# A change to a kernel

A Trainium2 kernel in Tile. Each change is traced through the code before it is run; then its result is given, and at the end why.

## The inputs

From the reference program:

~~~python
D_MODEL = 1024
BATCH = 1
SEQ = 512
DEPTH = 2
N_A_LAYERS = DEPTH // 2
N_B_LAYERS = DEPTH - N_A_LAYERS
Q_BLOCK = 128
NEG_INF = -1e30
NORM_EPS = 1e-6
NSA_HEADS = 16
NSA_GROUPS = 4
NSA_HPG = NSA_HEADS // NSA_GROUPS
NSA_DH = 64
CMP_BLOCK = 32
CMP_STRIDE = 16
CMP_HIDDEN = 256
SLC_BLOCK = 64
SLC_TOP = 16
WINDOW = 512
FORCE_SCORE = 1e4
NSA_IN_WIDTH = NSA_HEADS * NSA_DH + 6 * NSA_GROUPS * NSA_DH + 3 * NSA_HEADS
MLA_HEADS = 8
QK_NOPE = 128
QK_ROPE = 64
MLA_V = 128
Q_LORA = 384
KV_LORA = 256
ROPE_THETA = 10000.0
FFN_HIDDEN = -(-8 * D_MODEL // (3 * 256)) * 256
kernel_name = 'yoco_nsa_mla_hybrid'
_gather_bg = jax.vmap(jax.vmap(lambda src, idx: src[idx]))
~~~

The reference program's inputs, by name, type and shape:

~~~text
x: float32 [1, 512, 1024]
a_attn_norm: float32 [1, 1024]
a_w_in: float32 [1, 1024, 2608]
a_q_norm: float32 [1, 64]
a_kcmp_norm: float32 [1, 64]
a_kslc_norm: float32 [1, 64]
a_kwin_norm: float32 [1, 64]
a_cmp_pos_k: float32 [1, 32, 64]
a_cmp_pos_v: float32 [1, 32, 64]
a_cmp_k_w1: float32 [1, 2048, 256]
a_cmp_k_b1: float32 [1, 256]
a_cmp_k_w2: float32 [1, 256, 64]
a_cmp_v_w1: float32 [1, 2048, 256]
a_cmp_v_b1: float32 [1, 256]
a_cmp_v_w2: float32 [1, 256, 64]
a_w_out: float32 [1, 1024, 1024]
kv_norm: float32 [1024]
kv_w_a: float32 [1024, 320]
kv_c_norm: float32 [256]
kv_w_b: float32 [256, 2048]
kv_k_norm: float32 [192]
b_attn_norm: float32 [1, 1024]
b_w_q_a: float32 [1, 1024, 384]
b_q_a_norm: float32 [1, 384]
b_w_q_b: float32 [1, 384, 1536]
b_q_norm: float32 [1, 192]
b_w_out: float32 [1, 1024, 1024]
ffn_norm: float32 [2, 1024]
ffn_w_gate_up: float32 [2, 1024, 5632]
ffn_w_down: float32 [2, 2816, 1024]
~~~

## The kernel

This version passes the check below. Parts that the changes do not touch are left out, as marked.

~~~python
from contextlib import ExitStack
import numpy as np
import concourse.bass as bass
import concourse.tile as tile
from concourse import mybir
F32 = mybir.dt.float32
F32R = mybir.dt.float32r
AF = mybir.ActivationFunctionType
ALU = mybir.AluOpType
PSUM = bass.MemoryType.PSUM
P = 128
T = 512
NT = T // P
D = 1024
NC = D // P
EPS = 1e-6
HEADS = 16
GROUPS = 4
DH = 64
MH = 8
NOPE = 128
ROPE = 64
# ... lines 23 to 26 left out
BIG = 1e33
VECS = [("at", 8), ("f0", 8), ("f1", 8), ("kv", 8), ("ba", 8), ("kvc", 2), ("qa", 3), ("kn", 1), ("qn", 1),
        ("q", 1), ("ks", 1), ("kw", 1), ("kc", 1), ("rowok", 1), ("pos_k", 16), ("pos_v", 16)]
# ... lines 30 to 36 stand in the diff
        self.pool = pool
        self.raws = []
        self.pieces = []
        self.n_dma = self.n_high = self.n_low = self.n_take = 0
# ... lines 41 to 47 stand in the diff
        return len(self.raws) - 1
    def piece(self, key, r, k0, nk, c0, n):
        self.pieces.append((key, r, k0, nk, c0, n))
    def _dma(self):
        ap, nk, n, gain, eng = self.raws[self.n_dma]
        t = self.pool.tile([P, WRAW], F32, tag="wraw", name="wraw", bufs=3)
# ... lines 54 to 57 left out
    def _high(self):
        nc = self.nc
        key, r, k0, nk, c0, n = self.pieces[self.n_high]
        gain = self.raws[r][3]
# ... lines 62 to 68 stand in the diff
        else:
            for k in range(nk):
                nc.scalar.activation(hv[:, k], src[:, k], AF.Copy, scale=gain[:, k0 + k:k0 + k + 1])
        self.high[self.n_high] = (src, hv)
        self.n_high += 1
    def _low(self):
        nc = self.nc
# ... lines 76 to 82 stand in the diff
            e.tensor_tensor(lv, src, hv.bitcast(F32), op=ALU.subtract)
        else:
            for k in range(nk):
                nc.vector.scalar_tensor_tensor(lv[:, k], src[:, k], gain[:, k0 + k:k0 + k + 1], hv[:, k].bitcast(F32),
                                               op0=ALU.mult, op1=ALU.subtract)
# ... lines 88 to 96 left out
    def look(self, high, low):
        last = len(self.pieces)
        while self.n_high < min(self.n_take + high, last):
# ... lines 100 to 106 stand in the diff
        self.look(1 + high, 1 + low)
        r = self.pieces[i][1]
        while self.n_dma <= min(r + self.dma_ahead, len(self.raws) - 1):
            self._dma()
        self.n_take += 1
        return self.conv.pop(i)
# ... lines 113 to 121 left out
def in_order(entries):
    out, pos = [], 0
    for lag, f in entries:
        out.append((pos + lag, f))
        if lag == 0:
            pos += 1
    return [f for _, f in sorted(out, key=lambda e: e[0])]
def merge(a, b):
# ... lines 130 to 142 stand in the diff
        self.W = Weights(tc, self.wp)
    def run(self):
        self.consts()
        self.plan()
        self.nsa()
# ... lines 148 to 156 stand in the diff
    def xT(self, d):
        return self.xTs[d // 4][:, d % 4]
    def new_xhl(self):
        self.xH = self.main.tile([P, NC, T], F32R, tag="xh", name="xH")
        self.xL = self.main.tile([P, NC, T], F32R, tag="xl", name="xL")
    def mm(self, out, lhsT, rhs, start, stop):
        self.nc.tensor.matmul(out, lhsT, rhs, start=start, stop=stop)
    def mm3(self, out, lh, ll, rh, rl, start, stop):
        self.mm(out, lh, rh, start, False)
        self.mm(out, lh, rl, False, False)
        self.mm(out, ll, rh, False, stop)
    def split(self, hi, lo, src, scale=None):
# ... lines 169 to 180 left out
    def consts(self):
        nc, a = self.nc, self.a
        tmp = self.main.tile([P, T], F32, tag="ssq", name="idtmp")[:, :P]
        nc.gpsimd.memset(tmp, 0.0)
        nc.gpsimd.affine_select(out=tmp, in_=tmp, compare_op=ALU.not_equal, fill=1.0,
                                base=0, pattern=[[-1, P]], channel_multiplier=1)
# ... lines 187 to 193 stand in the diff
        nc.vector.memset(self.ones, 1.0)
        warm = self.cst.tile([P, 1], F32, name="warm")
        nc.scalar.activation(warm, self.ones[:, :1], AF.Exp)
        nv = sum(n for _, n in VECS)
        self.vec = self.cst.tile([P, nv], F32, name="vec")
# ... lines 199 to 202 left out
            self.v[name] = self.vec[:, o:o + n]
            o += n
    def more_consts(self):
# ... lines 206 to 212 stand in the diff
        self.gk = []
        for nm in ("ks", "kw", "kc"):
            g = self.cst.tile([P, 1], F32, name="gq" + nm)
            nc.vector.tensor_scalar(g, v[nm], v["q"], -(DH ** -0.5), op0=ALU.mult, op1=ALU.mult)
            self.gk.append(g)
        self.g_qn = self.cst.tile([P, 1], F32, name="g_qn")
# ... lines 219 to 227 stand in the diff
        def kcols(key, w_, K, c0, n, eng="dve", ks=2, gain=None, step=4):
            for k0 in range(0, K, step):
                nk = min(step, K - k0)
                r = W.raw(w_, k0, nk, c0, n, gain, eng)
                for k in range(0, nk, ks):
                    W.piece(key, r, k, min(ks, nk - k), 0, n)
        for u in self.LEAD + sum(self.FILL1, ()):
            if u in self.UNITS:
                c0, n, eng = self.UNITS[u]
# ... lines 237 to 246 stand in the diff
                for up in range(2):
                    kcols(f"gu{layer}", wg, NC, FF * up + 256 * jp, 256)
            for dp in range(D // 256):
                kcols(f"dn{layer}", wd, NFC, 256 * dp, 256)
        ffn(0)
        wka, wqa = a["kv_w_a"], a["b_w_q_a"][0]
        for k0, nk in ((0, 3), (3, 3), (6, 2)):
# ... lines 254 to 256 left out
        for k0, nk in ((0, 3), (3, 3), (6, 2)):
# ... lines 258 to 260 left out
        wkb, wqb, wbo = a["kv_w_b"], a["b_w_q_b"][0], a["b_w_out"][0]
        def up(key, w_, nk, n, p, eng):
            r = W.raw(w_, 0, nk, n * p, n, None, eng)
            for k in range(nk):
                W.piece(f"{key}{p}", r, k, 1, 0, n)
        def out(q, d0, d1, eng):
            for dd in range(d0, d1):
                kcols(f"bo{q}", wbo[512 * q:512 * q + 512], 4, 256 * dd, 256, eng)
        for key, p in (("kb", 0), ("qb", 0), ("kb", 1), ("qb", 1), ("qb", 2), ("kb", 2), ("qb", 3)):
# ... lines 270 to 276 stand in the diff
        self.ssq = self.main.tile([P, T], F32, name="ssq", tag="ssq")
    def finish_chunk(self, d, tmp, gain=None, tag=("qu", 2)):
        nc = self.nc
        x = self.xT(d)
        self.split(self.xH[:, d], self.xL[:, d], x, None if gain is None else gain[:, d:d + 1])
        if d == 0:
            nc.scalar.activation(self.ssq, x, AF.Square)
        else:
            sq = tmp.tile([P, T], F32, tag=tag[0], name="sq", bufs=tag[1])
            nc.scalar.activation(sq, x, AF.Square)
            nc.gpsimd.tensor_tensor(self.ssq, self.ssq, sq, op=ALU.add)
# ... lines 288 to 294 stand in the diff
        ms = tmp.tile([P, NT], F32, tag="ms", name="ms")
        self.mm(ps, self.ones, self.ssq, True, True)
        self.diagonals(ms, ps, [slice(t * P, (t + 1) * P) for t in range(NT)])
        nc.vector.tensor_scalar(ms, ms, 1.0 / D, EPS, op0=ALU.mult, op1=ALU.add)
# ... lines 299 to 301 left out
    def nsa(self):
        with ExitStack() as ctx:
            kp = self.pool(ctx, "nsa_keep")
            self.kn = [kp.tile([P, NT, 256], F32, name=f"kn{br}") for br in range(2)]
            self.V = kp.tile([P, 2, NT, GROUPS, P], F32R, name="V")
            self.sg = kp.tile([P, NT, 48], F32, name="sg")
# ... lines 308 to 324 stand in the diff
        ss = tmp.tile([P, 8], F32, tag="hss", name="hss", bufs=4)
        def squares():
            nc.scalar.activation(dst, v, AF.Square)
        def factors():
            nc.vector.tensor_reduce(ss, dst, axis=mybir.AxisListType.X, op=ALU.add)
# ... lines 330 to 335 left out
        def scaled():
            nc.vector.tensor_tensor(dst, v, ss.unsqueeze(2).to_broadcast([P, 8, DH]), op=ALU.mult)
        return squares, factors, scaled
    def keys_feat(self, ps, br, g, nb):
        nc = self.nc
        c = 32 * br
# ... lines 342 to 349 stand in the diff
        nc.vector.scalar_tensor_tensor(kl[:, c:], tr[:DH], gk, kh[:DH, c:].bitcast(F32),
                                       op0=ALU.mult, op1=ALU.subtract)
        if br:
# ... lines 353 to 359 stand in the diff
        tok = slice(i * P, (i + 1) * P)
        st = {"tiles": []}
        def head(h):
            if h == 0:
                st["sums"] = sb.tile([P, 4], F32, tag="sums", name="sums", bufs=4)
                st["mins"] = sb.tile([P, 8], F32, tag="mins", name="mins", bufs=4)
                if br:
                    st["c"] = sb.tile([P, 4, 32], F32, tag="sc", name="sc", bufs=2)
                    st["cm"] = sb.tile([P, 4], F32, tag="cm", name="cm", bufs=2)
                    st["cc"] = sb.tile([P, 4], F32, tag="cc", name="cc", bufs=2)
            kh, kl = self.kts[br, g]
            slope = 2.0 ** (-8.0 * (4 * g + h + 1) / HEADS)
            q = self.qs[:, 4 * g + h, tok]
# ... lines 373 to 379 stand in the diff
            m = 3e38
            parts = [(S[0][:, c0:c0 + w], 0, w)] if len(S) == 1 else [(S[0][:, c0:c0 + 256], 0, 256),
                                                                    (S[1][:, :w - 256], 256, w)]
            for j, (src, lo, hi) in enumerate(parts):
# ... lines 384 to 391 left out
            nc.scalar.activation(sp[:, :w], sp[:, :w], AF.Exp, bias=m, scale=-1.0,
                                 accum_out=st["sums"][:, h:h + 1])
            st["tiles"].append(sp)
            if h > 1:
                normed(h - 2)
# ... lines 397 to 409 stand in the diff
            nc.vector.tensor_reduce(cc, c, axis=mybir.AxisListType.X, op=ALU.add)
            nc.vector.reciprocal(cc, cc)
# ... lines 412 to 419 stand in the diff
        nc = self.nc
# ... lines 421 to 483 stand in the diff
        for n in range(len(steps) + 1):
            a = score(*steps[n]) if n < len(steps) else []
            body, end = value(*prev) if prev else ([], [])
            weave(merge(a, tail + body), fills[n])
            tail = end
            prev = steps[n] if n < len(steps) else None
        for f in tail + fills[len(steps) + 1]:
            f()
    def nsa_sel(self, ctx):
        nc, a, W = self.nc, self.a, self.W
# ... lines 494 to 501 stand in the diff
        for c in range(NC):
            xc.append(self.new_sp())
            nc.sync.dma_start(xc[c], x[:, c])
            if c % 2 == 0:
                W.prefetch(c // 2 + 1, min(c // 2 + 1, 2))
# ... lines 507 to 513 stand in the diff
        blk = cbuf[:, :1024].rearrange("p (s m g j) -> p s m g j", s=2, m=4, g=GROUPS)
        kc2 = cbuf[:, 1024:].rearrange("p (g f r d) -> p g f r d", f=2, g=GROUPS, r=2)
        kcT = cbuf[:, 1024:].rearrange("p (g j) -> p g j", g=GROUPS)
        nc.gpsimd.memset(cbuf[:, :1024].rearrange("p (m j) -> p m j", j=32)[:, :, 31:32], 0.0)
        rs = {}
        cur = {}
# ... lines 520 to 526 left out
            st = ps.tile([P, T], F32, tag="pt", name="rowst", bufs=2)
# ... lines 528 to 546 left out
        def banks(u, b):
            if u == "q0":
                return [ps.tile([P, T], F32, tag="S", name="acc", bufs=2) for _ in range(2)]
            if u == "vwg" and b == 0:
                return [ps.tile([P, T], F32, tag="acc", name="acc", bufs=3),
                        ps.tile([P, T], F32, tag="pv", name="acc", bufs=1)]
            return [ps.tile([P, T], F32, tag="acc", name="acc", bufs=3) for _ in range(2)]
        def projection(u):
            st = {}
            def product(k, b, t):
                if k == 0 and b == 0 and t == 0:
                    st["banks"] = banks(u, b)
                if b == 0 and t == 0:
                    st["w"] = W.take(u)
                wh, wl = st["w"]
                o = st["banks"][b][:, t * 256:t * 256 + 256]
                if u in ("kc", "vc"):
                    tok = slice(256 * b + t, 256 * b + t + 255, 2)
                else:
                    tok = slice((2 * b + t) * P, (2 * b + t + 1) * P)
                for kk in range(2):
                    c = 2 * k + kk
                    self.mm3(o, self.xH[:, c, tok], self.xL[:, c, tok], wh[:, kk], wl[:, kk],
                             c == 0 and t == 0, c == NC - 1 and t == 1)
# ... lines 571 to 592 left out
                st["w2"] = w = sb.tile([P, 2, 4, 2, DH], F32R, tag="qhl", name="qhl", bufs=1)
                self.split(w[:, :, :, 0], w[:, :, :, 1], st["u"][b].rearrange("p (t h) d -> p t h d", t=2))
            def q_feat(b, hp):
                tr = ps.tile([P, 2, 2, P], F32R, tag="pt", name="trq", bufs=2)
                for h in range(2):
                    for t in range(2):
                        nc.tensor.transpose(tr[:, h, t], st["w2"][:, t, 2 * hp + h].rearrange("p r d -> p (r d)"),
                                            self.identr)
# ... lines 601 to 634 left out
        def compression(kv):
# ... lines 636 to 640 left out
                tr = ps.tile([P, 2, 256], F32, tag="pt", name="trc", bufs=2)
# ... lines 642 to 652 left out
            def halves(k):
                self.split(blkHL[:, k % 2, 0], blkHL[:, k % 2, 1], blk[:, k % 2].rearrange("p m g j -> p m (g j)"))
            def product(k, j):
                if k == 0 and j == 0:
                    st["acc"] = ps.tile([P, T], F32, tag="acc", name="accm", bufs=3)
                wh, wl = W.take("w1" + kv)
                for kk in range(2):
                    m = 4 * k + 2 * j + kk
                    self.mm3(st["acc"][:, :256], blkHL[:, k % 2, 0, m % 4], blkHL[:, k % 2, 1, m % 4],
                             wh[:, kk], wl[:, kk], m == 0, m == 15)
# ... lines 663 to 665 left out
                nc.vector.tensor_tensor(z, st["acc"][:, :256], st["b1"], op=ALU.add)
# ... lines 667 to 678 left out
                tr = ps.tile([P, T], F32, tag="acc", name="trh", bufs=3)
# ... lines 680 to 696 left out
            def k_feat():
                tr = ps.tile([P, T], F32, tag="acc", name="trkc", bufs=3)
                nc.tensor.transpose(tr[:, :P], st["kn"].rearrange("p r d -> p (r d)"), self.ident)
                nc.scalar.activation(self.KcH, tr[:, :P], AF.Copy, scale=self.gk[2])
                nc.vector.scalar_tensor_tensor(self.KcL, tr[:DH, :P], self.gk[2][:DH],
                                               self.KcH[:DH].bitcast(F32), op0=ALU.mult, op1=ALU.subtract)
            def v_out():
                o = ps.tile([P, T], F32, tag="acc", name="cmpo", bufs=3)
                for g in range(GROUPS):
# ... lines 706 to 712 stand in the diff
                out += [(0, lambda k=k, j=j: product(k, j)) for j in range(2)]
                if k < 2:
                    out += [(-0.95, lambda k=k: prepare(k + 2)), (1, lambda k=k: halves(k + 2))]
            out += [(-0.9, gelu_a), (0.1, gelu_b), (1.1, gelu_c), (2.1, hidden)]
            if kv == "k":
                return out + [(4.1, k_out), (5.1, k_factor), (6.1, k_scaled), (7.1, k_feat)]
            return out + [(4.1, v_out)]
        def work(units, extra=()):
            out = sum([compression(u[2:]) if u in ("w1k", "w1v") else projection(u) for u in units], [])
            return in_order(out + list(extra))
# ... lines 723 to 789 stand in the diff
        with ExitStack() as ctx:
            sb = self.pool(ctx, f"ffn{layer}_sb")
            ps = self.pool(ctx, f"ffn{layer}_ps", PSUM)
# ... lines 793 to 795 left out
            key = f"gu{layer}"
            acc = None
# ... lines 798 to 804 left out
            for jp in range(NFC // 2):
                acc = [[ps.tile([P, T], F32, tag="acc", name="acc", bufs=6) for _ in range(2)] for _ in range(2)]
                for up in range(2):
                    for pc in range(4):
                        wh, wl = W.take(key)
                        for j in range(2):
                            cs = slice(j * P, (j + 1) * P)
# ... lines 812 to 826 left out
            key = f"dn{layer}"
            if not last:
                self.begin_stage()
                for dp in range(NC // 2):
                    acc = [ps.tile([P, T], F32, tag="acc", name="dacc", bufs=6) for _ in range(2)]
                    for pc in range(NFC // 2):
                        wh, wl = W.take(key)
                        for j in range(2):
                            cs = slice(j * P, (j + 1) * P)
# ... lines 836 to 843 left out
            else:
                for dp in range(NC // 2):
                    acc = [ps.tile([P, T], F32, tag="acc", name="dacc", bufs=6) for _ in range(2)]
# ... lines 847 to 867 left out
        self.M0 = self.main.tile([P, T], F32, tag="dist", name="M0")
# ... lines 869 to 893 left out
    def mla_attn(self, sb, ps):
        nc, W = self.nc, self.W
        BANKS = {"S": 2, "pt": 2, "pv": 1, "acc": 3}
# ... lines 897 to 903 left out
        low = {}
# ... lines 905 to 909 left out
            def product(c, t):
                if c == 0:
                    st[t] = bank(tags[t], "acc")
                if t == 0:
                    st["w"] = W.take(key)
                wh, wl = st["w"]
                self.mm3(st[t][:, :width], self.xH[:, c, tok(t)], self.xL[:, c, tok(t)], wh[:, 0], wl[:, 0],
                         c == 0, c == NC - 1)
# ... lines 918 to 923 left out
                junk = sb.tile([P, T], F32R, tag="ph", name="lsq", bufs=2)
# ... lines 925 to 972 left out
        pc = {}
        def tokens(part):
            if "tok" not in low:
                low["tok"] = self.main.tile([P, NC * T], F32, tag="xl", name="tok_buf")
# ... lines 977 to 986 left out
            def product(t, k):
                if t == 0:
                    st["w"].append(W.take(f"kb{p}"))
                    if k == 0:
                        V[p] = [sb.tile([P, 2, NT, P], F32R, tag="V" + x, name="V" + x, bufs=2) for x in "HL"]
                if k == 0:
                    st[t] = bank("acc", "kacc")
                wh, wl = st["w"][k]
                self.mm3(st[t], ckH[:, k, tok(t)], ckL[:, k, tok(t)], wh[:, 0], wl[:, 0], k == 0, k == 1)
# ... lines 996 to 1012 left out
                    nc.gpsimd.tensor_scalar(tokens("kp")[:, t, h], kpe[:, t].unsqueeze(1).to_broadcast([P, 2, ROPE]),
                                            ss[:, h:h + 1], 1.0, op0=ALU.mult, op1=ALU.mult)
# ... lines 1015 to 1022 left out
            def product(t, k):
                if t == 0:
                    st["w"].append(W.take(f"qb{p}", *((1, 0) if k == 2 else ())))
                if k == 0:
                    st[t] = bank("acc", "qacc")
                wh, wl = st["w"][k]
                self.mm3(st[t][:, :384], qaH[:, k, tok(t)], qaL[:, k, tok(t)], wh[:, 0], wl[:, 0], k == 0, k == 2)
                if t == NT - 1:
                    W.look(min(k, 1), 1 if k else 0)
# ... lines 1032 to 1062 left out
                    nc.tensor.transpose(tr[:, tok(t)], src.rearrange("p r d -> p (r d)") if part == "kp" else src, self.ident)
# ... lines 1064 to 1090 left out
        def keys_feat(h):
            return feature_major("kn", h) + feature_major("kp", h)
        def queries_feat(p):
            return feature_major("qn", 2 * p) + feature_major("qn", 2 * p + 1) + feature_major("qp", 2 * p)
        sps = {}
        def score_pieces(h):
            st = {}
            def block(n):
                d, i = hd[h], QORDER[n]
                w = P * (i + 1)
                nk = max(256, w)
                hf = slice(64 * (h % 2), 64 * (h % 2) + 64)
                S = bank("S", "S")
                So = S[:, :nk]
                self.mm(So, d["qnH"][:, tok(i)], d["knH"][:, :nk], True, False)
                self.mm(So, d["qnH"][:, tok(i)], d["knL"][:, :nk], False, False)
                self.mm(So, d["qnL"][:, tok(i)], d["knH"][:, :nk], False, False)
                self.mm(So, d["qp"][:, tok(i)], d["kpH"][:, :nk], False, False)
                self.mm(So, d["qp"][hf, tok(i)], d["kpL"][hf, :nk], False, True)
                big = i >= 2
                sp = sb.tile([P, T if big else 256], F32, tag="spA" if big else "spB", name="sp", bufs=4)
                m = sb.tile([P, 2], F32, tag="st", name="st", bufs=6)
                nc.vector.tensor_tensor_reduce(out=sp[:, :w], in0=S[:, :w], in1=self.M0[:, T - w:], op0=ALU.add,
                                               op1=ALU.min, scale=1.0, scalar=3e38, accum_out=m[:, 0:1])
                nc.scalar.activation(sp[:, :w], sp[:, :w], AF.Exp, bias=m[:, 0:1], scale=-1.0, accum_out=m[:, 1:2])
                sps[h, i] = sp
                st[n] = m
                if n:
                    normed(n - 1)
            def normed(n):
                i = QORDER[n]
                sp, r = sps[h, i][:, :P * (i + 1)], st[n][:, 1:2]
                nc.vector.reciprocal(r, r)
                nc.gpsimd.tensor_scalar(sp, sp, r, 1.0, op0=ALU.mult, op1=ALU.mult)
            return [lambda n=n: block(n) for n in range(NT)] + [lambda: normed(NT - 1)]
# ... lines 1126 to 1128 left out
        def value_pieces(h):
            st = {}
            def transposed(b):
                pt = bank("pt", "pt")
# ... lines 1133 to 1137 left out
                else:
                    ph, pl = [sb.tile([P, T], F32R, tag="p" + x, name="p" + x, bufs=2) for x in "hl"]
                    st[b] = pt[:, c:], ph[:, c:], pl[:, c:], (ph[:, c:], pl[:, c:])
                nc.scalar.copy(st[b][1], st[b][0])
            def low_part(b):
                src, ph, pl, _ = st[b]
                nc.vector.tensor_tensor(pl, src, ph.bitcast(F32), op=ALU.subtract)
            def product(b):
                if b == 0:
                    st["pv"] = bank("pv", "pv")
                ph, pl = st[b][3]
                VH, VL = [v[:, h % 2, b] for v in V[h // 2]]
                o = st["pv"][:, min(b * P, T - 256):]
                self.mm(o, VH, ph, b == 0, False)
                self.mm(o, VL, ph, False, False)
                self.mm(o, VH, pl, False, b == NT - 1)
# ... lines 1154 to 1157 left out
            def low_out():
                oh, ol = oT[h // 2]
                nc.vector.tensor_tensor(ol[:, h % 2], st["pv"], oh[:, h % 2].bitcast(F32), op=ALU.subtract)
            body = [lambda: transposed(0)]
            for b in range(NT):
                if b + 1 < NT:
                    body.append(lambda b=b: (low_part(b), transposed(b + 1)))
                else:
                    body.append(lambda b=b: low_part(b))
                body.append(lambda b=b: product(b))
# ... lines 1168 to 1174 stand in the diff
        lead += down("qa", QL, QL, ("S", "S", "acc", "acc"), q_parts, self.v["qa"], 4)
        for f in in_order(lead + keys(0)[:0]):
            f()
        for f in in_order(keys(0) + queries(0) + keys_feat(0) + keys_feat(1) + keys(1) + queries_feat(0)):
            f()
        fills = [[] for _ in range(MH + 2)]
        fills[0] = in_order(queries(1) + keys_feat(2))
        both = in_order(keys_feat(3) + queries_feat(1) + queries(2))
        fills[1], fills[2] = both[:len(both) // 2 + 4], both[len(both) // 2 + 4:]
        fills[3] = in_order(keys(2) + queries_feat(2) + keys_feat(4) + keys_feat(5))
        fills[4] = in_order(queries(3))
        fills[5] = in_order(keys(3) + queries_feat(3) + keys_feat(6) + keys_feat(7) + o_pieces(0, 8))
        fills[6] = in_order(o_pieces(8, 20))
# ... lines 1188 to 1200 stand in the diff
    u = np.arange(T)[None, :] - (T - P)
    dist = np.where(u <= p, (p - u).astype(f), f(BIG)).astype(f)
    mask = np.where(u <= p, f(0), f(BIG)).astype(f)
# ... lines 1204 to 1209 left out
    def rows(v):
# ... lines 1211 to 1215 left out
def layouts(a):
# ... lines 1217 to 1220 left out
    src = {
# ... lines 1222 to 1228 left out
    rows = {"b1k": a["a_cmp_k_b1"][0], "b1v": a["a_cmp_v_b1"][0],
# ... lines 1230 to 1253 left out
~~~

## The check

Each version is built for the chip and then run in the instruction-level simulator with its race detector on. The run must end, and the outputs must be finite and agree with the reference within bounds. A version can fail by a data race, a semaphore race, a deadlock, NaN or inf, wrong values, a read of memory that it has not written, or a refusal by the build. The simulator fills memory that was never written with NaN and refuses most reads of bytes that still belong to an earlier tile. Tile gives a tile its slot at its first write; tiles of one tag take their slots in the order in which the code first writes them, while other ready work may be reordered; a deadlock over slots is found when the kernel is built.

## Change 1, to the kernel above

~~~diff
--- before.py
+++ after.py
@@ -30,7 +30,20 @@
 ROWS = [("b1k", 256), ("b1v", 256), ("pek", 64), ("peq", 64)]
 WRAW = 1152
 WCONV = 608
-QORDER = (3, 2, 1, 0)
+QORDER = (2, 3, 0, 1)
+MS = (3, 4, 6, 7)
+MO = [4 * d + k for kk in ((0, 1), (2,), (3,)) for d in range(4) for k in kk] + list(range(16, 32))
+E_cm = lambda nc: nc.gpsimd
+E_hl = lambda nc: nc.vector
+E_cc = lambda nc: nc.vector
+NSP = 8
+DAH = 2
+NWH = 4
+NWL = 3
+THI = 1
+TLO = 1
+OE = "pool"
+W1E = "pool"
 class Weights:
     def __init__(self, tc, pool):
         self.nc = tc.nc
@@ -41,7 +54,7 @@
         self.raw_tiles = {}
         self.high = {}
         self.conv = {}
-        self.dma_ahead = 2
+        self.dma_ahead = DAH
     def raw(self, w, k0, nk, c0, n, gain=None, eng="dve"):
         ap = w[k0 * P:(k0 + nk) * P, c0:c0 + n].rearrange("(k p) n -> p k n", p=P)
         self.raws.append((ap, nk, n, None if gain is None else gain[:, k0:k0 + nk], eng))
@@ -62,7 +75,7 @@
         while self.n_dma <= r:
             self._dma()
         src = self.raw_tiles[r][:, k0:k0 + nk, c0:c0 + n]
-        h = self.pool.tile([P, WCONV], F32R, tag="wh", name="wh", bufs=4)
+        h = self.pool.tile([P, WCONV], F32R, tag="wh", name="wh", bufs=NWH)
         hv = h[:, :nk * n].rearrange("p (k n) -> p k n", n=n)
         if gain is None:
             nc.scalar.copy(hv, src)
@@ -76,7 +89,7 @@
         key, r, k0, nk, c0, n = self.pieces[self.n_low]
         gain, eng = self.raws[r][3], self.raws[r][4]
         src, hv = self.high.pop(self.n_low)
-        l = self.pool.tile([P, WCONV], F32R, tag="wl", name="wl", bufs=3)
+        l = self.pool.tile([P, WCONV], F32R, tag="wl", name="wl", bufs=NWL)
         lv = l[:, :nk * n].rearrange("p (k n) -> p k n", n=n)
         if gain is None:
             e = nc.gpsimd if eng == "pool" else nc.vector
@@ -100,7 +113,7 @@
             self._high()
         while self.n_low < min(self.n_take + low, self.n_high):
             self._low()
-    def take(self, key, high=2, low=1):
+    def take(self, key, high=THI, low=TLO):
         i = self.n_take
         assert self.pieces[i][0] == key, (key, self.pieces[i])
         self.look(1 + min(high, 1), 1 + low)
@@ -130,13 +143,20 @@
     pos = [(1.0 * (i + 0.5) / len(a), f) for i, f in enumerate(a)]
     pos += [(0.1 + 0.9 * (i + 0.5) / len(b), f) for i, f in enumerate(b)]
     return [f for _, f in sorted(pos, key=lambda e: e[0])]
+RB = lambda g, i, br: br
+SHORT = lambda g, i, br: i < 2
+SPLIT = 2
+BANKS1 = {"S": 2, "pt": 2, "pv": 1, "acc": 3, "otmp": 1}
+BANKS2 = {"S": 3, "pt": 2, "pv": 2, "acc": 1, "otmp": 2}
+NKH = 4
+O0, O1 = 9, 24
+NP2 = 2
 class Kernel:
-    def __init__(self, ctx, tc, a, out, dbg=None):
+    def __init__(self, ctx, tc, a, out):
         self.tc = tc
         self.nc = tc.nc
         self.a = a
         self.out = out
-        self.dbg = dbg or {}
         self.cst = ctx.enter_context(tc.tile_pool(name="cst", bufs=1))
         self.main = ctx.enter_context(tc.tile_pool(name="main", bufs=1))
         self.wp = ctx.enter_context(tc.tile_pool(name="wp", bufs=1))
@@ -148,9 +168,6 @@
         self.ffn(0)
         self.mla()
         self.ffn(1)
-    def dump(self, key, ap):
-        if key in self.dbg:
-            self.nc.sync.dma_start(self.dbg[key], ap)
     def pool(self, ctx, name, space=None):
         kw = {} if space is None else {"space": space}
         return ctx.enter_context(self.tc.tile_pool(name=name, bufs=1, reuse_waits="tile", **kw))
@@ -187,7 +204,7 @@
         self.identr = self.cst.tile([P, P], F32R, name="ident")
         nc.vector.tensor_copy(self.identr, tmp)
         self.ident = self.identr.bitcast(F32)
-        self.junk = self.cst.tile([P, P], F32, name="junk")
+        self.Dc = self.cst.tile([P, NT, 32], F32, name="Dc")
         self.mhalf = self.cst.tile([P, 32], F32, name="mhalf")
         nc.vector.memset(self.mhalf, -0.5)
         self.ones = self.cst.tile([P, P], F32, name="ones")
@@ -206,7 +223,6 @@
         nc, a, v = self.nc, self.a, self.v
         self.D0 = self.main.tile([P, T], F32, tag="dist", name="D0")
         nc.scalar.dma_start(self.D0, a["c_dist"])
-        self.Dc = self.cst.tile([P, NT, 32], F32, name="Dc")
         nc.scalar.dma_start(self.Dc, a["c_cdist"])
         self.hs = self.cst.tile([P, GROUPS, 8], F32, name="hs")
         nc.scalar.dma_start(self.hs, a["c_hscale"])
@@ -219,9 +235,9 @@
         nc.vector.tensor_scalar(self.g_qn, v["qn"], -((NOPE + ROPE) ** -0.5), None, op0=ALU.mult)
     UNITS = {"ksl": (1536, 256, "dve"), "vsl": (1792, 256, "dve"), "kc": (1024, 256, "dve"),
              "vc": (1280, 256, "dve"), "kw": (2048, 256, "dve"), "vwg": (2304, 304, "dve"),
-             "q0": (0, 256, "dve"), "q1": (256, 256, "pool"), "q2": (512, 256, "pool"), "q3": (768, 256, "pool")}
+             "q0": (0, 256, "dve"), "q1": (256, 256, "pool"), "q2": (512, 256, "dve"), "q3": (768, 256, "dve")}
     LEAD = ("ksl", "q0", "vwg")
-    FILL1 = (("vsl",), ("q1", "kc"), ("q2", "w1k"), ("q3", "vc"), ("kw", "w1v"))
+    FILL1 = (("vsl",), ("kc", "q1", "w1k", "q2"), ("vc", "q3", "w1v", "kw"))
     def plan(self):
         a, W = self.a, self.W
         w, wo = a["a_w_in"][0], a["a_w_out"][0]
@@ -237,10 +253,16 @@
                 for _ in range(2 if u == "vwg" else 1):
                     kcols(u, w, NC, c0, n, eng, step=2 if u in ("ksl", "vwg") else 4)
             else:
-                kcols(u, a[f"a_cmp_{u[2:]}_w1"][0], 16, 0, 256)
+                kcols(u, a[f"a_cmp_{u[2:]}_w1"][0], 16, 0, 256, W1E)
         for q in range(2):
             for dd in range(NC // 2):
-                kcols(f"o{q}", wo[512 * q:512 * q + 512], 4, 256 * dd, 256, "pool" if q == 0 else "dve")
+                if q == 0 or dd > 1:
+                    kcols(f"o{q}", wo[512 * q:512 * q + 512], 4, 256 * dd, 256, OE if q == 0 else "dve")
+                elif dd == 0:
+                    rr = [W.raw(wo[512:], 0, 4, 256 * e, 256, None, "dve") for e in range(2)]
+                    for k in (0, 2):
+                        for r in rr:
+                            W.piece("o1", r, k, 2, 0, 256)
         def ffn(layer):
             wg, wd = a["ffn_w_gate_up"][layer], a["ffn_w_down"][layer]
             for jp in range(NFC // 2):
@@ -270,7 +292,11 @@
             up(key, *((wkb, 2, 512) if key == "kb" else (wqb, 3, 384)), p, "dve")
         up("kb", wkb, 2, 512, 3, "pool")
         out(0, 0, 4, "dve")
-        out(1, 0, 4, "dve")
+        rr = [W.raw(wbo[512:], 0, 4, 256 * dd, 256, None, "dve") for dd in range(2)]
+        for k in (0, 2):
+            for r in rr:
+                W.piece("bo1", r, k, 2, 0, 256)
+        out(1, 2, 4, "dve")
         ffn(1)
     def begin_stage(self):
         self.new_xhl()
@@ -288,7 +314,7 @@
     def diagonals(self, out, ps, cols):
         nc = self.nc
         for c, cs in enumerate(cols):
-            nc.vector.tensor_tensor_reduce(out=self.junk, in0=ps[:, cs], in1=self.ident, op0=ALU.mult, op1=ALU.add,
+            nc.vector.tensor_tensor_reduce(out=self.ssq[:, :P], in0=ps[:, cs], in1=self.ident, op0=ALU.mult, op1=ALU.add,
                                            scale=1.0, scalar=0.0, accum_out=out[:, c:c + 1])
     def row_ss(self, ps, tmp):
         nc = self.nc
@@ -308,17 +334,17 @@
             self.E = kp.tile([P, NT], F32, name="E")
             self.KcH = kp.tile([P, P], F32R, name="KcH")
             self.KcL = kp.tile([DH, P], F32R, name="KcL")
-            self.VC = kp.tile([32, GROUPS, DH], F32, name="VC")
+            self.VC = kp.tile([64, GROUPS, P], F32R, name="VC")
             self.qs = kp.tile([P, HEADS, T], F32R, name="qs")
-            self.osl = [kp.tile([P, 2, T], F32, tag="osl", name="osl", bufs=5) for _ in range(GROUPS)]
-            self.oL = {}
+            self.osl = [kp.tile([P, 2, T], F32, name=f"osl{g}") for g in range(SPLIT)]
+            self.pv = {}
             self.sps = {}
             self.kts = {}
             self.kp = kp
             with ExitStack() as c1:
                 self.nsa_sel(c1)
             with ExitStack() as c2:
-                self.nsa_win(c2)
+                self.nsa_rest(c2)
     def head_norm(self, tmp, bank, dst, b, hs=None):
         nc = self.nc
         v = bank.rearrange("p (h d) -> p h d", d=DH)
@@ -342,8 +368,8 @@
         tr = ps.tile([P, T], F32, tag="pt", name="trk", bufs=nb)
         for t in range(NT):
             nc.tensor.transpose(tr[:DH, t * P:(t + 1) * P], self.kn[br][:, t, g * DH:(g + 1) * DH], self.ident)
-        kh = self.kp.tile([P, T + 32], F32R, tag="kh", name="kh", bufs=2)[:, :T + c]
-        kl = self.kp.tile([DH, T + 32], F32R, tag="kl", name="kl", bufs=2)[:, :T + c]
+        kh = self.kp.tile([P, T + 32], F32R, tag="kh", name="kh", bufs=NKH)[:, :T + c]
+        kl = self.kp.tile([DH, T + 32], F32R, tag="kl", name="kl", bufs=NKH)[:, :T + c]
         gk = self.gk[br][:DH]
         for o in range(2):
             nc.scalar.activation(kh[64 * o:64 * o + 64, c:], tr[:DH], AF.Copy, scale=gk)
@@ -353,7 +379,7 @@
             nc.scalar.copy(kh[:, :c], self.KcH[:, 32 * g:32 * g + 32].bitcast(F32))
             nc.scalar.copy(kl[:, :c], self.KcL[:, 32 * g:32 * g + 32].bitcast(F32))
         self.kts[br, g] = (kh, kl)
-    def score_pieces(self, sb, ps, g, i, br, nS):
+    def score_pieces(self, sb, ps, g, i, br):
         nc = self.nc
         w = P * (i + 1)
         c0 = 32 * br
@@ -373,7 +399,7 @@
             cuts = [0, max(256, c0 + w)] if c0 + w <= T else [0, c0 + 256, c0 + w]
             S = []
             for lo, hi in zip(cuts, cuts[1:]):
-                S.append(ps.tile([P, T], F32, tag="S", name="S", bufs=nS))
+                S.append(ps.tile([P, T], F32, tag="S", name="S", bufs=self.banks["S"]))
                 self.mm(S[-1][:, :hi - lo], q, kh[:, lo:hi], True, False)
                 self.mm(S[-1][:, :hi - lo], q[:DH], kl[:, lo:hi], False, True)
             sp = self.new_sp()
@@ -397,13 +423,17 @@
         def normed(h):
             r = st["sums"][:, h:h + 1]
             c = 12 * g + 3 * h + 1 + br
-            nc.vector.reciprocal(r, r)
+            if not RB(g, i, br):
+                nc.vector.reciprocal(r, r)
+            elif h % 2 == 0:
+                rr = st["sums"][:, h:h + 2]
+                nc.vector.reciprocal(rr, rr)
             sp = st["tiles"][h]
             nc.gpsimd.tensor_scalar(sp[:, :w], sp[:, :w], r, self.sg[:, i, c:c + 1], op0=ALU.mult, op1=ALU.mult)
             self.sps[g, i, br] = st["tiles"]
         def cmp_exp():
             c = st["c"]
-            nc.gpsimd.tensor_tensor(c, c, st["cm"].unsqueeze(2).to_broadcast([P, 4, 32]), op=ALU.subtract)
+            E_cm(nc).tensor_tensor(c, c, st["cm"].unsqueeze(2).to_broadcast([P, 4, 32]), op=ALU.subtract)
             nc.scalar.activation(c, c, AF.Exp, scale=-1.0)
         def cmp_normed():
             c, cc = st["c"], st["cc"]
@@ -412,8 +442,10 @@
             nc.vector.tensor_tensor(cc, cc, self.sg[:, i, 12 * g:12 * g + 12:3], op=ALU.mult)
             if i == 0:
                 nc.vector.tensor_scalar(cc, cc, self.v["rowok"], None, op0=ALU.mult)
-            nc.gpsimd.tensor_tensor(c, c, cc.unsqueeze(2).to_broadcast([P, 4, 32]), op=ALU.mult)
-            self.sps[g, i, 2] = c
+            E_cc(nc).tensor_tensor(c, c, cc.unsqueeze(2).to_broadcast([P, 4, 32]), op=ALU.mult)
+            self.sps[g, i, 2] = hl = sb.tile([P, 4, 2, 32], F32R, tag="chl", name="chl", bufs=2)
+            nc.scalar.copy(hl[:, :, 0], c)
+            E_hl(nc).tensor_tensor(hl[:, :, 1], c, hl[:, :, 0].bitcast(F32), op=ALU.subtract)
         pieces = [lambda h=h: head(h) for h in range(4)] + [lambda: normed(2), lambda: normed(3)]
         return pieces + ([cmp_exp, cmp_normed] if br else [])
     def value_pieces(self, sb, ps, g, i, br):
@@ -421,63 +453,90 @@
         st = {}
         n = i + 1
         tok = slice(i * P, (i + 1) * P)
+        fused = g >= SPLIT
+        first, last = not (fused and br), br or not fused
+        short = SHORT(g, i, br)
         def transposed(b):
-            pt = ps.tile([P, T], F32, tag="pt", name="pt", bufs=2 + br)
+            pt = ps.tile([P, T], F32, tag="pt", name="pt", bufs=self.banks["pt"])
             for h in range(4):
                 nc.tensor.transpose(pt[:, h * P:(h + 1) * P], self.sps[g, i, br][h][:, b * P:(b + 1) * P], self.ident)
             ph, pl = self.new_p()
             nc.scalar.copy(ph, pt)
             st[b] = pt, ph, pl
         def cmp_transposed():
-            pt = ps.tile([P, T], F32, tag="pt", name="pt", bufs=2 + br)
+            pt = ps.tile([P, T], F32R, tag="pt", name="pt", bufs=self.banks["pt"])
             for h in range(4):
-                nc.tensor.transpose(pt[:32, h * P:(h + 1) * P], self.sps[g, i, 2][:, h], self.ident)
-            st["c"] = sb.tile([32, T], F32, tag="pc", name="pc", bufs=2)
-            nc.scalar.copy(st["c"], pt[:32])
+                nc.tensor.transpose(pt[:64, h * P:(h + 1) * P],
+                                    self.sps[g, i, 2][:, h].rearrange("p r j -> p (r j)"), self.identr)
+            st["c"] = sb.tile([64, T], F32R, tag="pc", name="pc", bufs=2)
+            nc.scalar.copy(st["c"], pt[:64].bitcast(F32))
         def low(b):
             pt, ph, pl = st[b]
             nc.vector.tensor_tensor(pl, pt, ph.bitcast(F32), op=ALU.subtract)
         def product(b):
-            if b == 0:
-                st["pv"] = ps.tile([P, T], F32, tag="pv", name="pv", bufs=1 + br)
-            pv = st["pv"]
-            pt, ph, pl = st.pop(b)
+            if b == 0 and first:
+                self.pv[g, i] = ps.tile([P, T], F32, tag="pv", name="pv", bufs=self.banks["pv"])
+            pv = self.pv[g, i]
+            _, ph, pl = st.pop(b)
             v = self.V[:, br, b, g]
-            self.mm(pv, v, ph, b == 0, False)
-            if br and b == n - 1:
-                self.mm(pv[:DH], self.VC[:, g], st["c"], False, False)
-            self.mm(pv, v, pl, False, b == n - 1)
+            start, stop = first and b == 0, last and b == n - 1
+            cmp = br and b == n - 1
+            if short:
+                pv = pv[:DH]
+                self.mm(pv, v[:, :DH], ph, start, False)
+                self.mm(pv, v[:, DH:], ph, False, False)
+                if cmp:
+                    self.mm(pv, self.VC[:, g, :DH], st["c"], False, False)
+                    self.mm(pv, self.VC[:32, g, DH:], st["c"][:32], False, False)
+                self.mm(pv, v[:, :DH], pl, False, stop)
+            else:
+                self.mm(pv, v, ph, start, False)
+                if cmp:
+                    self.mm(pv, self.VC[:, g], st["c"], False, False)
+                self.mm(pv, v, pl, False, stop)
+        def halves():
+            hi, lo = [self.pv[g, i][r * DH:(r + 1) * DH].rearrange("p (r o q) -> p r o q", o=2, q=P) for r in range(2)]
+            return [(hi[:, :, o], lo[:, :, o], slice(64 * o, 64 * o + 64)) for o in range(2)]
         def low_half():
-            st["tm"] = tm = sb.tile([P, 2, P], F32, tag="otmp", name="otmp", bufs=1 + br)
-            for o in range(2):
-                nc.scalar.copy(tm[64 * o:64 * o + 64],
-                               st["pv"][DH:].rearrange("p (r o q) -> p r o q", o=2, q=P)[:, :, o])
+            if not short:
+                st["tm"] = sb.tile([P, 2, P], F32, tag="otmp", name="otmp", bufs=self.banks["otmp"])
+                for _, lo, rows in halves():
+                    nc.scalar.copy(st["tm"][rows], lo)
         def summed():
-            osl, tm = self.osl[g][:, :, tok], st["tm"]
-            dst = tm if br else osl
-            for o in range(2):
-                rows = slice(64 * o, 64 * o + 64)
-                nc.vector.tensor_tensor(dst[rows], st["pv"][:DH].rearrange("p (r o q) -> p r o q", o=2, q=P)[:, :, o],
-                                        tm[rows], op=ALU.add)
+            osl = None if fused else self.osl[g][:, :, tok]
+            for hi, _, rows in halves():
+                if not short:
+                    dst = osl if not br else st["tm"]
+                    nc.vector.tensor_tensor(dst[rows], hi, st["tm"][rows], op=ALU.add)
+                elif not br:
+                    nc.scalar.copy(osl[rows], hi)
+                elif not fused:
+                    nc.vector.tensor_tensor(osl[rows], hi, osl[rows], op=ALU.add)
             if br:
-                nc.gpsimd.tensor_tensor(osl, osl, tm, op=ALU.add)
-                nc.gpsimd.tensor_scalar(self.oH[:, 2 * g:2 * g + 2, tok], osl, 1.0, 1.0, op0=ALU.mult, op1=ALU.mult)
+                oh, ol = self.oH[g][:, :, tok], self.oL[g][:, :, tok]
+                if short and fused:
+                    for hi, _, rows in halves():
+                        nc.scalar.copy(oh[rows], hi)
+                        nc.vector.tensor_tensor(ol[rows], hi, oh[rows].bitcast(F32), op=ALU.subtract)
+                    return
+                if not short and not fused:
+                    nc.gpsimd.tensor_tensor(osl, osl, st["tm"], op=ALU.add)
+                st["o"] = osl if not fused else st["tm"]
+                nc.scalar.copy(oh, st["o"])
         def low_part():
-            if g not in self.oL:
-                self.oL[g] = self.kp.tile([P, 2, T], F32R, tag="osl", name="oL", bufs=5)
-            nc.gpsimd.tensor_tensor(self.oL[g][:, :, tok], self.osl[g][:, :, tok], self.oH[:, 2 * g:2 * g + 2, tok].bitcast(F32), op=ALU.subtract)
-        lag = 1
+            if not (short and fused):
+                nc.gpsimd.tensor_tensor(self.oL[g][:, :, tok], st["o"], self.oH[g][:, :, tok].bitcast(F32), op=ALU.subtract)
         body = []
-        for b in range(n + lag):
+        for b in range(n + 1):
             if b < n:
                 body.append(lambda b=b: transposed(b))
-            elif br and b == n:
+            elif br:
                 body.append(cmp_transposed)
-            if 0 <= b - lag + 1 < n:
-                body.append(lambda b=b: low(b - lag + 1))
-            if b >= lag:
-                body.append(lambda b=b: product(b - lag))
-        return body, [low_half, summed] + ([low_part] if br else [])
+            if b < n:
+                body.append(lambda b=b: low(b))
+            if b >= 1:
+                body.append(lambda b=b: product(b - 1))
+        return body, ([low_half, summed] if last else []) + ([low_part] if br else [])
     def attend(self, steps, score, value, fills):
         prev = None
         tail = []
@@ -494,8 +553,9 @@
         sb = self.pool(ctx, "sel_sb")
         ps = self.pool(ctx, "sel_ps", PSUM)
         x = a["l_xT"].rearrange("(c p) t -> p c t", p=P)
+        self.banks = BANKS1
         self.begin_stage()
-        self.new_sp = lambda: sb.tile([P, T], F32, tag="sp", name="sp", bufs=8)
+        self.new_sp = lambda: sb.tile([P, T], F32, tag="sp", name="sp", bufs=NSP)
         self.new_p = lambda: [sb.tile([P, T], F32R, tag="p" + x, name="p" + x, bufs=2) for x in "hl"]
         w2 = {}
         xc = []
@@ -507,7 +567,7 @@
             self.split(self.xH[:, c], self.xL[:, c], xc[c], self.v["at"][:, c:c + 1])
         self.more_consts()
         for kv in "kv":
-            w2[kv] = sb.tile([P, 2, DH], F32, name="w2" + kv)
+            w2[kv] = sb.tile([P, 2, DH], F32, name="w2" + kv, tag="w2")
             nc.sync.dma_start(w2[kv], a[f"a_cmp_{kv}_w2"][0].rearrange("(k p) n -> p k n", p=P))
         blkHL = self.main.tile([P, 2, 2, 4, P], F32R, tag="xTa", name="blkHL")
         cbuf = self.main.tile([P, 2048], F32, tag="xTb", name="cbuf")
@@ -706,7 +766,11 @@
                     for k in range(2):
                         self.mm(o[:32, g * DH:(g + 1) * DH], st["hT"][:, k, g * 32:(g + 1) * 32], w2[kv][:, k],
                                 k == 0, k == 1)
-                nc.scalar.copy(self.VC, o[:32, :256].rearrange("p (g d) -> p g d", d=DH))
+                src = o[:32, :256].rearrange("p (g d) -> p g d", d=DH)
+                hi = self.VC[:32, :, :DH]
+                nc.scalar.copy(hi, src)
+                nc.vector.tensor_tensor(self.VC[:32, :, DH:], src, hi.bitcast(F32), op=ALU.subtract)
+                nc.scalar.copy(self.VC[32:], self.VC[:32].bitcast(F32))
             out = [(-8.9, lambda: blocks(0)), (-7.9, lambda: blocks(1)), (-7, lambda: prepare(0)), (-5, lambda: prepare(1)),
                    (-4, lambda: halves(0)), (-2, lambda: halves(1))]
             for k in range(4):
@@ -723,67 +787,74 @@
         keys = lambda br, g: (lambda: self.keys_feat(ps, br, g, 2))
         for f in work(self.LEAD, [(-8, keys(0, 0))]):
             f()
-        steps = [(g, i, 0) for g in range(GROUPS) for i in QORDER]
+        steps = [(g, i, 0) for g in range(SPLIT) for i in QORDER]
         fills = [work(self.FILL1[0])]
-        for g in range(GROUPS):
-            fill = work(self.FILL1[g + 1], [(-10, keys(0, g + 1))] if g + 1 < GROUPS else [(9, keys(1, 0))])
+        for g in range(SPLIT):
+            fill = work(self.FILL1[g + 1], [(-10, keys(0, g + 1))] if g + 1 < SPLIT else [(9, keys(1, 0))])
             m = 4 if g else 3
             n = -(-len(fill) // m)
             fills += [fill[n * s:n * s + n] for s in range(m)]
         fills += [[], []]
-        self.attend(steps, lambda g, i, br: self.score_pieces(sb, ps, g, i, br, 2),
+        self.attend(steps, lambda g, i, br: self.score_pieces(sb, ps, g, i, br),
                     lambda g, i, br: self.value_pieces(sb, ps, g, i, br), fills)
-    def nsa_win(self, ctx):
+    def nsa_rest(self, ctx):
         nc, W = self.nc, self.W
-        sb = self.pool(ctx, "win_sb")
-        ps = self.pool(ctx, "win_ps", PSUM)
+        sb = self.pool(ctx, "rest_sb")
+        ps = self.pool(ctx, "rest_ps", PSUM)
+        self.banks = BANKS2
         x = self.a["l_xT"].rearrange("(c p) t -> p c t", p=P)
         self.xTs = []
         for n in range(2):
             self.xTs.append(self.main.tile([P, 4, T], F32, tag="xT" + "ab"[n], name="xT"))
             nc.scalar.dma_start(self.xTs[n], x[:, 4 * n:4 * n + 4])
-        spr = self.main.tile([P, NC, T], F32, tag="xh", name="spring")
-        pr = self.main.tile([P, NC, T], F32R, tag="xl", name="pring")
-        cnt = [0, 0]
+        oHL = self.main.tile([P, 4, 2, T], F32R, tag="xl", name="oHL")
+        self.oH, self.oL = [[oHL[:, 2 * r + g] for g in range(2)] for r in range(2)]
+        for g in range(2, GROUPS):
+            self.oH.append(sb.tile([P, 2, T], F32R, name=f"oH{g}"))
+            self.oL.append(sb.tile([P, 2, T], F32R, name=f"oL{g}"))
+        ring = self.main.tile([P, NC, T], F32, tag="xh", name="spring")
+        cnt = [0]
         def new_sp():
             cnt[0] += 1
-            return spr[:, cnt[0] % 8]
-        def new_p():
-            cnt[1] += 1
-            j = 2 * (cnt[1] % 4)
-            return pr[:, j], pr[:, j + 1]
-        self.new_sp, self.new_p = new_sp, new_p
-        self.oH = sb.tile([P, NC, T], F32R, name="oH")
+            return ring[:, cnt[0] % NC]
+        self.new_sp = new_sp
+        self.new_p = lambda: [sb.tile([P, T], F32R, tag="p" + x, name="p" + x, bufs=NP2) for x in "hl"]
         cur = {}
-        keys = lambda g: (lambda: self.keys_feat(ps, 1, g, 3))
+        keys = lambda br, g: (lambda: self.keys_feat(ps, br, g, self.banks["pt"]))
         def o_piece(q, j):
-            self.out_piece(f"o{q}", j // 4, j % 4, 4, [self.oH[:, 4 * q + k] for k in range(4)],
-                           [self.oL[2 * q + k // 2][:, k % 2] for k in range(4)], ps, cur, *(("S", 2) if q else ("oacc", 1)))
-        steps = [(g, i, 1) for g in range(GROUPS) for i in QORDER]
+            tag = "acc" if not q or j < 4 else "S" if j < 16 else "pt"
+            self.out_piece(f"o{q}", j // 4, j % 4, 4, [self.oH[2 * q + k // 2][:, k % 2] for k in range(4)],
+                           [self.oL[2 * q + k // 2][:, k % 2] for k in range(4)], ps, cur, tag, self.banks[tag])
+        steps = [(g, i, 1) for g in range(SPLIT) for i in QORDER]
+        steps += [(g, i, br) for g in range(SPLIT, GROUPS) for i in QORDER for br in range(2)]
         fills = [[] for _ in range(len(steps) + 2)]
-        for g in range(1, GROUPS):
-            fills[4 * g - 2].append(keys(g))
+        at = {}
+        for n, (g, i, br) in enumerate(steps):
+            at.setdefault((br, g), n)
+        for (br, g), n in at.items():
+            if n:
+                fills[n - 2].append(keys(br, g))
         for j in range(NC * 4):
-            fills[9 + 7 * j // (NC * 4)].append(lambda j=j: o_piece(0, j))
-        fills[9][:0] = [lambda: None] * 4
-        self.attend(steps, lambda g, i, br: self.score_pieces(sb, ps, g, i, br, 2),
+            fills[O0 + (O1 - O0) * j // (NC * 4)].append(lambda j=j: o_piece(0, j))
+        fills[O0][:0] = [lambda: None] * 4
+        self.attend(steps, lambda g, i, br: self.score_pieces(sb, ps, g, i, br),
                     lambda g, i, br: self.value_pieces(sb, ps, g, i, br), fills)
         self.begin_stage()
-        for j in range(4 * NC):
+        for j in (0, 1, 4, 5, 8, 9, 12, 13, 2, 3, 6, 7, 10, 11, 14, 15, *range(16, 4 * NC)):
             o_piece(1, j)
             if j % 4 == 3:
                 self.finish_chunk(j // 4, sb, self.v["f0"])
     def out_piece(self, key, d, k, nk, oh, ol, ps, pc, tag, bufs):
         nc, W = self.nc, self.W
         if d % 2 == 0 and k % 2 == 0:
-            pc[k] = W.take(key)
+            pc[k, d // 2] = W.take(key)
         if k == 0:
-            pc["acc"] = ps.tile([P, T], F32, tag=tag, name="oacc", bufs=bufs)
-        wh, wl = pc[k - k % 2]
+            pc["acc", d] = ps.tile([P, T], F32, tag=tag, name="oacc", bufs=bufs)
+        wh, wl = pc[k - k % 2, d // 2]
         cs = slice((d % 2) * P, (d % 2) * P + P)
-        self.mm3(pc["acc"], wh[:, k % 2, cs], wl[:, k % 2, cs], oh[k], ol[k], k == 0, k == nk - 1)
+        self.mm3(pc["acc", d], wh[:, k % 2, cs], wl[:, k % 2, cs], oh[k], ol[k], k == 0, k == nk - 1)
         if k == nk - 1:
-            nc.vector.tensor_tensor(self.xT(d), pc["acc"], self.xT(d), op=ALU.add)
+            nc.vector.tensor_tensor(self.xT(d), pc.pop(("acc", d)), self.xT(d), op=ALU.add)
     def ffn(self, layer):
         nc, W = self.nc, self.W
         last = layer == 1
@@ -1168,7 +1239,7 @@
             return body, [high_out, low_out]
         def o_piece(q, j):
             oh, ol = [[oT[2 * q + k // 2][x][:, k % 2] for k in range(4)] for x in range(2)]
-            self.out_piece(f"bo{q}", j // 4, j % 4, 4, oh, ol, ps, pc, *(("S", 2) if q else ("acc", 3)))
+            self.out_piece(f"bo{q}", j // 4, j % 4, 4, oh, ol, ps, pc, *(("S", BANKS["S"]) if q and j // 4 in MS else ("acc", BANKS["acc"])))
         def o_pieces(a, b):
             return [(0, lambda j=j: o_piece(0, j)) for j in range(a, b)]
         lead = down("kva", KVL, KVL + ROPE, ("acc", "acc", "acc", "pv"), lambda: (ckH, ckL), self.v["kvc"], 7)
@@ -1188,13 +1259,13 @@
         fills[7] = in_order(o_pieces(20, 32))
         self.attend([(h,) for h in range(MH)], score_pieces, value_pieces, fills)
         self.begin_stage()
-        for j in range(4 * NC):
+        for j in MO:
             o_piece(1, j)
             if j % 4 == 3:
                 self.finish_chunk(j // 4, sb, self.v["f1"], tag=("spA", 4))
-def yoco_kernel(tc, a, out, dbg=None):
+def yoco_kernel(tc, a, out):
     with ExitStack() as ctx:
-        Kernel(ctx, tc, a, out, dbg).run()
+        Kernel(ctx, tc, a, out).run()
 def shape_constants():
     f = np.float32
     p = np.arange(P)[:, None]
~~~

### Trace

**Step 1. Inventory.**
- Constants: QORDER becomes (2,3,0,1); the MS, MO, BANKS1, BANKS2, SPLIT, O0 and O1 tables are new.
- Weights: `take` defaults go from high 2 to 1; wh stays 4, wl 3, `dma_ahead` 2.
- `junk` is removed and `diagonals` writes `self.ssq[:, :P]`; Dc is allocated earlier.
- UNITS engines, FILL1 order, and the o1 and bo1 piece order change.
- NSA keep pool: VC is [64,4,128] F32R, osl has 2 tiles, kh and kl have 4 slots.
- Score pieces: paired reciprocals and the hi/lo tile `chl`.
- Value pieces: fused selected and window groups, and the short form.
- `w2` tiles share one tag; `v_out` fills four parts of VC.
- `nsa_win` becomes `nsa_rest`; `out_piece` keys change; the o and bo loops are reordered.
- `dbg` and `dump` are removed.

**Step 2. `diagonals`.** `row_ss` issues `self.mm(ps, self.ones, self.ssq, True, True)` before the new writes to `self.ssq[:, :P]`. Is a sum still needed afterwards? In `row_ss` ssq is not read again, and Tile orders the write behind the matmul. The selection stage calls `begin_stage` first, so the name exists. The row-statistics lines 528 to 546 are left out.

**Step 3. Fills in selection.** There are 8 steps, and fills number 1+3+4+2 = 10 = len(steps)+2. Group 1 starts at n=4. By then fills[1..3] have emitted q1 and keys(0,1), which sits at lag -10 from the end. `vsl` is in fills[0], before value at n=1. keys(1,0) sits at lag 9 after everything, so it follows kw and `k_feat`. The plan walks LEAD + FILL1, the same order as the lag-0 takes.

**Step 4. kc to w1k.** Formerly a fill boundary separated them. Now q1 does, with an apparent 16 lag-0 products, so `blocks(0)` at -8.9 lands about 7.1 products after kc ends. Is kc evacuated by then? Those lines are left out. For the acc tag, q1 holds two banks while accm passes through the third, and q2 holds two while trh, then the `k_out` tile, then trkc pass through it one after another; nothing printed needs a fourth.

**Step 5. `w2` with one slot.** `tag="w2"` in a bufs=1 pool makes the DMA of w2["v"] wait until w2["k"] is released, yet it is traced before the users of w2["k"]. Is there a cycle? The users of w2["k"] need the k compression and weight DMAs, none of which reads w2["v"]. Other ready work may go ahead of the waiting DMA, so the sync queue need not be filled behind it. First writes stay k, then v. There is no cycle.

**Step 6. VC and cmp.** Rows 0 to 31 hold hi | lo, and `nc.scalar.copy(self.VC[32:], ...)` duplicates them. All 64 rows × 128 columns are written. The transpose of `p (r j)` puts c-hi in rows 0–31 and c-lo in rows 32–63. The full product gives hi·(ch+cl) in the lower half and lo·(ch+cl) in the upper. The short form adds hi·(ch+cl) and lo·ch into `pv[:DH]`. F32R operands have F32R writers, and pt for this transpose is F32R. Each out-partition start is 0, 32 or 64. The values agree to the dropped lo·lo term.

**Step 7. Accumulation groups.** For g=2, i=2, br=0: first is true, last false, start at b=0, no stop. br=1: first false, the same `self.pv[g, i]` bank, stop at b=2. `short` depends on i alone, so both halves cover the same partitions. Does another start hit that bank meanwhile? pv has two slots and the tile is read only in the br=1 tail. No. For g<2 each branch starts and stops alone. The short form never reads `pv[DH:]`, since `low_half` is guarded and `summed` skips lo.

**Step 8. `summed` by case.** Unfused br=0 writes osl. Unfused br=1 adds to osl, then oh and ol. Fused long uses tm as `st["o"]`; fused short writes oh and ol from PSUM and returns, and `low_part` does nothing. Each vector operation has one PSUM input at most. The gpsimd operations have only SBUF operands.

**Step 9. Reciprocals.** `normed(0)` runs in head 2 and inverts sums 0 and 1, both complete. `normed(2)` runs after head 3 and inverts 2 and 3. `normed(1)` and `normed(3)` skip it. Each is inverted once.

**Step 10. Rest schedule.** 8+16 = 24 steps, 26 fills. First positions: (1,1) n=4, (0,2) 8, (1,2) 9, (0,3) 16, (1,3) 17; keys go two fills earlier. With four kh slots, the fifth key set (0,2) replaces (0,0), whose readers ended in selection, and the seventh (0,3) replaces (1,0). o pieces occupy fills 9 to 23. fills[9] has four empty entries, then j=0,1,2. j=2 reads group 1, whose last tail is at the front of n=9: its third function is about fifth of twenty. `weave` is left out; proportional spacing puts j=2 far later.

**Step 11. PSUM.** BANKS1: 2+2+1+3 = 8. BANKS2: 3+2+2+1 = 8. For o1, d=0 is in acc and d=1,2,3 in S: four accumulators in four slots. In MLA d=0,1,2 use acc (3) and d=3 uses S.

**Step 12. o1 weights.** Pieces are r0k0, r1k0, r0k2, r1k2; takes come at j=0, 8, 2, 10, which matches. wl has 3 slots: take 2 writes low 3 over weight 0 (last used j=5); take 3 writes low 4 over weight 1 (last used j=13). Does the wraw DMA overwrite r0 early? Take 1 fetches r0+3 into r0's slot, but the `look` before it has emitted high and low of piece 2, r0's last. MO gives 0,1,4,5,8,9,12,13,2,6,10,14,3,7,11,15; takes again at 0, 8, 2, 10, and finish order is d=0,1,2,3.

**Step 13. Stage change.** `begin_stage` takes tags xh and xl. oHL (xl) holds groups 0 and 1, which among the o pieces only q=0 reads, all emitted. q=1 reads groups 2 and 3 in sb. The spring ring has eight slices and four per step; a slice returns after its value step.

**Step 14. MLA order.** i=2 and 3 go to spA, 0 and 1 to spB, two each per head with four slots. All blocks of a head precede its values.

**Step 15. Space in rest.** Bytes per partition:
- main: 16384·2 + 8192·2 + 2048·2 = 53248
- weights: 13824+9728+7296 = 30848
- keep: 8192+16384+768+16+1024+2048+32768+8192+17408 = 86800
- rest: 16384+8192+1024+2048+4096+2048+4096 = 37888, plus about 300
- visible constants: about 2200

The total is near 211300 against 212992 (208 KiB, a figure the Trainium skill's SBUF page gives as approximate). It fits on visible tiles. If the 2560 bytes of row constants sat in cst it would not, and their allocation is left out. The selection stage shrinks.

**Step 16. Weighing.** No printed line gives a certain fault. Open points are space, first, and kc's lag. The riskiest new access is the fused br=1 product into the open bank; `first, last = not (fused and br), br or not fused` closes it. The forecast is a pass.

Verdict before the run: it passes the check (chance of passing: 77 in 100).

### Result

The version passed the check.

## Why change 1 passed

A near version deadlocked:

~~~text
DeadlockException: Deadlock detected!
Tile M0_7451 (needed by I-7452, InstDMACopy from kernel.py::940) is waiting for a slot of tag 'dist' of pool 'main' (bufs=1); all of that tag's slots are held by D0_151.
Tile osl_93 (needed by I-2108, InstTensorTensor from kernel.py::510) is waiting for a slot of tag 'osl' (without tag= or offset=, a tile's tag is its name) of pool 'nsa_keep' (bufs=1); all of that tag's slots are held by osl_92.
Tile pv_2187 (needed by I-2188, InstMatmult from kernel.py::180) is waiting for a slot of tag 'pv' (without tag= or offset=, a tile's tag is its name) of pool 'sel_ps' (bufs=1); all of that tag's slots are held by pv_2014.
[cut]
~~~

From that version to this one:

~~~diff
--- before.py
+++ after.py
@@ -238,5 +238,5 @@
              "q0": (0, 256, "dve"), "q1": (256, 256, "pool"), "q2": (512, 256, "dve"), "q3": (768, 256, "dve")}
     LEAD = ("ksl", "q0", "vwg")
-    FILL1 = (("vsl",), ("q1", "kc", "w1k", "q2"), ("vc", "q3", "w1v", "kw"))
+    FILL1 = (("vsl",), ("kc", "q1", "w1k", "q2"), ("vc", "q3", "w1v", "kw"))
     def plan(self):
         a, W = self.a, self.W
@@ -337,5 +337,5 @@
             self.VC = kp.tile([64, GROUPS, P], F32R, name="VC")
             self.qs = kp.tile([P, HEADS, T], F32R, name="qs")
-            self.osl = [kp.tile([P, 2, T], F32, name="osl") for _ in range(SPLIT)]
+            self.osl = [kp.tile([P, 2, T], F32, name=f"osl{g}") for g in range(SPLIT)]
             self.pv = {}
             self.sps = {}
@@ -811,6 +811,6 @@
         self.oH, self.oL = [[oHL[:, 2 * r + g] for g in range(2)] for r in range(2)]
         for g in range(2, GROUPS):
-            self.oH.append(sb.tile([P, 2, T], F32R, name="oH"))
-            self.oL.append(sb.tile([P, 2, T], F32R, name="oL"))
+            self.oH.append(sb.tile([P, 2, T], F32R, name=f"oH{g}"))
+            self.oL.append(sb.tile([P, 2, T], F32R, name=f"oL{g}"))
         ring = self.main.tile([P, NC, T], F32, tag="xh", name="spring")
         cnt = [0]
~~~

The place most easily broken is slot identity in a `bufs=1` pool. Without `tag=`, "a tile's tag is its name", says the message. The near version gave both `osl` tiles `name="osl"`, hence one slot.

`osl[0]` is first written by `summed` in selection group 0 and read again in `nsa_rest`, by the `br` = 1 steps of group 0. `osl[1]` is first written in selection group 1, before that last reader. The message shows this: `osl_93` waits for the slot held by `osl_92`. `pv_2187` waiting on `pv_2014` likely follows, since the blocked `InstTensorTensor` is likely the add in `summed` that reads that bank. `M0_7451` waiting on `D0_151` is likely further downstream.

Here `name=f"osl{g}"` gives each group its own slot. In the old kernel, `tag="osl", name="osl", bufs=5` protected the four `osl` tiles and `oL`.

`name=f"oH{g}"` and `name=f"oL{g}"` remove the same sharing. With one slot, group 3's tile would need group 2's released, yet the q=1 products after `attend` read both. The printed part of the message names neither, and no run with that pair alone is shown. Nothing printed ties the `FILL1` order to the deadlock.

On a chip. No chip run of this version is shown, and a pass in the simulator leaves that open.

The trace in hindsight. The outcome was right, but the deciding risk was never examined. Step 1 notes "osl has 2 tiles" and step 15 budgets 8192 bytes for them, yet no step asks whether their names give two slots; step 5 asks that only of `w2`.

Step 9 is false: "`normed(1)` and `normed(3)` skip it" holds only for `br` = 1. `RB` returns `br`, so with `br` = 0 all four heads invert their own sum, and `normed(0)` inverts only sum 0. Each sum is still inverted once.

Step 4 is incomplete where it says "Formerly a fill boundary separated them": the old `FILL1` also had `q2` between `kc` and `w1k`, so one projection stood between them before as well as after the change.

Steps 2, 4 and 10 lean on left-out lines, and step 5's view of the sync queue is a guess. The pass settles the doubts on space, kc's lag and `w2`'s shared slot for the build and simulator.

To carry over. When a change drops an explicit `tag` and `bufs` from tiles made in a comprehension or loop in a `bufs=1` pool, check that each tile live at the same time has its own name, and compare each one's first write with the last read of the tile before it.
